# A change to a kernel

A Trainium2 kernel in Tile. Each change is traced through the code before it is run; then its result is given, and at the end why.

## The inputs

From the reference program:

~~~python
D_MODEL = 1024
BATCH = 1
SEQ = 512
DEPTH = 1
CHUNK = 64
Q_BLOCK = 128
HEAD_DIM = 64
N_HEADS_DSA = 8
N_HEADS_SB = 8
IDX_HEADS = 8
IDX_DIM = 64
TOPK_MAX = 256
N_REL_BUCKETS = 32
REL_MAX_DIST = 128
D_FF = 2816
CONV_WIDTH = 3
LN_EPS = 1e-5
DEEPNORM_ALPHA = (2.0 * DEPTH) ** 0.25
DEEPNORM_BETA = (8.0 * DEPTH) ** -0.25
WIDTH_DSA = N_HEADS_DSA * HEAD_DIM
WIDTH_SB = N_HEADS_SB * HEAD_DIM
IN_SIZES = (WIDTH_DSA, WIDTH_DSA, WIDTH_DSA, IDX_HEADS * IDX_DIM, IDX_DIM, IDX_HEADS,
            WIDTH_SB, WIDTH_SB, WIDTH_SB, D_MODEL, D_MODEL)
N_IN = sum(IN_SIZES)
IN_OFFSETS = tuple(int(o) for o in np.cumsum(IN_SIZES)[:-1])
kernel_name = 'hybrid_dsa_stickbreak_convffn_deepnorm'
_drawn_inputs = setup_inputs
def setup_inputs(seed: int = 0) -> dict:
    key = jax.random.key(seed)
    ks = jax.random.split(key, 16)
    f32 = jnp.float32
    nrm = lambda k, shape, scale: jax.random.normal(k, shape, f32) * scale
    return {
        'x': nrm(ks[0], (BATCH, SEQ, D_MODEL), 1.0),
        'rel_bias': nrm(ks[1], (N_REL_BUCKETS, N_HEADS_DSA), 0.5),
        'w_in': nrm(ks[2], (DEPTH, D_MODEL, N_IN), D_MODEL ** -0.5),
        'b_gates': nrm(ks[3], (DEPTH, 2, D_MODEL), 0.02),
        'w_branch_dsa': nrm(ks[4], (DEPTH, WIDTH_DSA, D_MODEL), WIDTH_DSA ** -0.5),
        'w_branch_sb': nrm(ks[5], (DEPTH, WIDTH_SB, D_MODEL), WIDTH_SB ** -0.5),
        'w_out': nrm(ks[6], (DEPTH, D_MODEL, D_MODEL), DEEPNORM_BETA * D_MODEL ** -0.5),
        'ln1_g': 1.0 + nrm(ks[7], (DEPTH, D_MODEL), 0.02),
        'ln1_b': nrm(ks[8], (DEPTH, D_MODEL), 0.02),
        'w_ffn_in': nrm(ks[9], (DEPTH, D_MODEL, 2 * D_FF), D_MODEL ** -0.5),
        'conv_w': nrm(ks[10], (DEPTH, CONV_WIDTH, D_FF), CONV_WIDTH ** -0.5),
        'conv_b': nrm(ks[11], (DEPTH, D_FF), 0.02),
        'w_ffn_out': nrm(ks[12], (DEPTH, D_FF, D_MODEL), DEEPNORM_BETA * D_FF ** -0.5),
        'ln2_g': 1.0 + nrm(ks[13], (DEPTH, D_MODEL), 0.02),
        'ln2_b': nrm(ks[14], (DEPTH, D_MODEL), 0.02),
    }
def setup_inputs(seed=0):
    import zlib
    import numpy as np
    out = dict(_drawn_inputs(seed))
    spreads = {}
    factors = {'rel_bias': 2.856,
     'b_gates': 33.916,
     'ln1_g': 2.73,
     'ln1_b': 2.835,
     'conv_b': 8.0,
     'ln2_g': 7.491,
     'ln2_b': 7.867}
    for name, (base, spread) in spreads.items():
        noise = np.random.default_rng([zlib.crc32(name.encode()), seed]).standard_normal(out[name].shape)
        drawn = base * np.exp(spread * noise) if base else spread * noise
        out[name] = __import__('jax').numpy.asarray(drawn.astype(out[name].dtype))
    for name, factor in factors.items():
        out[name] = (out[name] * factor).astype(out[name].dtype)
    return out
~~~

## The kernel

This version passes the check below.

~~~python
import math
from contextlib import ExitStack
import numpy as np
import concourse.bass as bass
import concourse.tile as tile
from concourse import mybir
from concourse.masks import make_identity
from concourse._compat import with_exitstack
F32 = mybir.dt.float32
F32R = mybir.dt.float32r
AF = mybir.ActivationFunctionType
ALU = mybir.AluOpType
PSUM = bass.MemoryType.PSUM
S = 512
D = 1024
DFF = 2816
H = 8
NB = 4
KC = D // 128
FC = DFF // 128
NREL = 640
ALPHA = 2.0 ** 0.25
EPS = 1e-5
NSEL = 128
BIG = 1.0e30
INVALID = -3.0e38
TAKEN = -3.3e38
OFF = {0: 0, 2: 128, 3: 512, 1: 1024}
ATT = 1280
def r32(ap):
    return ap.bitcast(F32)
class Stream:
    def __init__(self, nc, raw, ring, pieces, ahead_load, ahead_split):
        self.nc, self.raw, self.ring, self.pieces = nc, raw, ring, pieces
        self.al, self.asp = ahead_load, ahead_split
        self.loaded, self.split, self.used = {}, {}, 0
        self.nl = self.ns = 0
    def _advance(self, upto):
        nc = self.nc
        n = len(self.pieces)
        while self.nl < min(n, upto + self.al):
            key, src = self.pieces[self.nl]
            w = src.shape[-1]
            t = self.raw.tile([128, 1024], F32, tag="raw", name=f"raw_{self.nl}")
            nc.sync.dma_start(t[:, :w], src)
            self.loaded[self.nl] = (t, w)
            self.nl += 1
        while self.ns < min(n, upto + self.asp, self.nl):
            t, w = self.loaded.pop(self.ns)
            hi = self.ring.tile([128, 1024], F32R, tag="whi", name=f"whi_{self.ns}")
            lo = self.ring.tile([128, 1024], F32R, tag="wlo", name=f"wlo_{self.ns}")
            nc.scalar.activation(hi[:, :w], t[:, :w], AF.Copy)
            nc.vector.tensor_sub(lo[:, :w], t[:, :w], r32(hi[:, :w]))
            self.split[self.ns] = (hi, lo)
            self.ns += 1
    def get(self, key):
        i = self.used
        assert self.pieces[i][0] == key, (self.pieces[i][0], key)
        self._advance(i + 1)
        self.used += 1
        return self.split.pop(i)
@with_exitstack
def tile_block(ctx: ExitStack, tc: tile.TileContext, xT, xN, w_qi, w_ki, w_t, w_v, w_br, w_o, w_fi, w_fo,
               bg, cw, rel, onehot, lnp, out):
    nc = tc.nc
    def close(p):
        p.__exit__(None, None, None)
    def open_pool(name, side=None, **kw):
        c = tc.tile_pool(name=name, bufs=1, side=side, **kw)
        return c, c.__enter__()
    cst = ctx.enter_context(tc.tile_pool(name="cst", bufs=1))
    rawp = ctx.enter_context(tc.tile_pool(name="rawp", bufs=3))
    ring = ctx.enter_context(tc.tile_pool(name="ring", bufs=3))
    psA = ctx.enter_context(tc.tile_pool(name="psA", bufs=4, space=PSUM))
    psB = ctx.enter_context(tc.tile_pool(name="psB", bufs=4, space=PSUM))
    xc, xp = open_pool("xp", side="right")
    bc, bp = open_pool("bp")
    def pa(name):
        return psA.tile([128, 512], F32, tag="A", name=name)
    def pb(name):
        return psB.tile([128, 512], F32, tag="B", name=name)
    order = [(f"qi{k}", w_qi[k]) for k in range(KC)]
    order.append(("ki", w_ki))
    tchunk = [0]
    def add_t(key):
        order.append((key, w_t[tchunk[0]]))
        tchunk[0] += 1
    order += [(f"vs{g}", w_v[0, g]) for g in range(4)]
    add_t("qs0"), add_t("ks0")
    for p in range(4):
        if p < 3:
            add_t(f"qs{p+1}"), add_t(f"ks{p+1}")
        add_t(f"gb{2*p}"), add_t(f"gb{2*p+1}")
    add_t("qa0"), add_t("ka0")
    order += [(f"va{g}", w_v[1, g]) for g in range(4)]
    for p in range(4):
        order.append((f"bs{p}", w_br[1, p]))
        if p < 3:
            add_t(f"qa{p+1}"), add_t(f"ka{p+1}")
    for p in range(4):
        order.append((f"ba{p}", w_br[0, p]))
        add_t(f"ga{2*p}"), add_t(f"ga{2*p+1}")
    for f in range(FC):
        order.append((f"u{f}", w_fi[2 * f]))
        order.append((f"g{f}", w_fi[2 * f + 1]))
        if f >= 1 and f % 2 == 1:
            order.append((f"d0_{f//2}", w_fo[0, f // 2]))
    order += [(f"d1a_{i}", w_fo[1, i]) for i in range(FC // 2)]
    order += [(f"d1b_{i}", w_fo[1, i]) for i in range(FC // 2)]
    st = Stream(nc, rawp, ring, order, 3, 3)
    ident = cst.tile([128, 128], F32, name="ident")
    make_identity(nc, ident)
    first = cst.tile([128, 512], F32, name="first")
    nc.gpsimd.memset(first, 0.0)
    nc.gpsimd.affine_select(first, first, pattern=[[1, 512]], compare_op=ALU.not_equal, fill=1.0,
                            base=-383, channel_multiplier=-1)
    mhalf = cst.tile([128, 1], F32, name="mhalf")
    nc.gpsimd.memset(mhalf, -0.5)
    bgt = cst.tile([128, 16], F32, name="bgt")
    cwt = cst.tile([128, FC, 4], F32, name="cwt")
    xh, xl = [], []
    qps = [pa(f"qi_ps{n}") for n in range(4)]
    for k in range(KC):
        xr = bp.tile([128, 512], F32, tag="k", bufs=4, name=f"xr{k}")
        nc.sync.dma_start(xr, xT[k * 128:(k + 1) * 128, :])
        h = xp.tile([128, 512], F32R, tag="xh", bufs=KC, name=f"xh{k}")
        l = xp.tile([128, 512], F32R, tag="xl", bufs=KC, name=f"xl{k}")
        nc.scalar.activation(h, xr, AF.Copy)
        nc.vector.tensor_sub(l, xr, r32(h))
        xh.append(h)
        xl.append(l)
        wh, wl = st.get(f"qi{k}")
        for n in range(4):
            c = slice(n * 128, n * 128 + 128)
            nc.tensor.matmul(qps[n], wh[:, c], h, start=(k == 0), stop=False)
            nc.tensor.matmul(qps[n], wh[:, c], l, start=False, stop=False)
            nc.tensor.matmul(qps[n], wl[:, c], h, start=False, stop=(k == KC - 1))
    nc.gpsimd.dma_start(bgt, bg)
    nc.gpsimd.dma_start(cwt.rearrange("p a b -> p (a b)"), cw)
    oh = bp.tile([32, NREL], F32, tag="beta", bufs=2, name="oh")
    rb = cst.tile([32, H], F32, name="rb")
    nc.gpsimd.dma_start(oh, onehot)
    nc.gpsimd.dma_start(rb, rel)
    line = bp.tile([H, NREL], F32, tag="beta", bufs=2, name="line")
    for a, b in ((0, 512), (512, NREL)):
        ps = pb("line_ps")
        nc.tensor.matmul(ps[:H, :b - a], rb, oh[:, a:b], start=True, stop=True)
        nc.scalar.activation(line[:, a:b], ps[:H, :b - a], AF.Copy, scale=-1.0)
    s_line = nc.dram_tensor("s_line", (H, NREL), F32, kind="Internal").ap()
    s_win = nc.dram_tensor("s_win", (H, 128, 512), F32, kind="Internal").ap()
    nc.gpsimd.dma_start(s_line, line)
    nc.gpsimd.dma_start(s_win, bass.AP(tensor=s_line.tensor, offset=s_line.offset + 127,
                                       ap=[[NREL, H], [-1, 128], [1, 512]]))
    def proj_t(key, M=128):
        wh, wl = st.get(key)
        ps = pa(f"{key}_ps")
        for k in range(KC):
            c = slice(k * M, k * M + M)
            nc.tensor.matmul(ps[:M], wh[:, c], xh[k], start=(k == 0), stop=False)
            nc.tensor.matmul(ps[:M], wh[:, c], xl[k], start=False, stop=False)
            nc.tensor.matmul(ps[:M], wl[:, c], xh[k], start=False, stop=(k == KC - 1))
        return ps
    def stack_hl(ps, tag, bufs, name):
        a = bp.tile([128, 512], F32R, tag=tag, bufs=bufs, name=f"{name}a")
        b = bp.tile([128, 512], F32R, tag=tag, bufs=bufs, name=f"{name}b")
        nc.scalar.activation(a[0:64], ps[0:64], AF.Copy)
        nc.scalar.activation(b[64:128], ps[64:128], AF.Copy)
        nc.vector.tensor_sub(a[64:128], ps[0:64], r32(a[0:64]))
        nc.vector.tensor_sub(b[0:64], ps[64:128], r32(b[64:128]))
        return a, b
    def stack_dup(ps, scale, name):
        a = bp.tile([128, 2, 512], F32R, tag="q", bufs=4, name=f"{name}a")
        b = bp.tile([128, 2, 512], F32R, tag="q", bufs=4, name=f"{name}b")
        for t, own, oth in ((a, slice(0, 64), slice(64, 128)), (b, slice(64, 128), slice(0, 64))):
            nc.scalar.activation(t[own, 0], ps[own], AF.Copy, scale=scale)
            nc.vector.scalar_tensor_tensor(t[own, 1], ps[own], scale, r32(t[own, 0]), op0=ALU.mult, op1=ALU.subtract)
            nc.sync.dma_start(r32(t[oth]), r32(t[own]))
        return a, b
    def proj_v(which, name):
        pss = [pa(f"{name}_ps{i}") for i in range(NB)]
        for g in range(4):
            wh, wl = st.get(f"{which}{g}")
            for kk in range(2):
                k = 2 * g + kk
                c = slice(kk * 512, kk * 512 + 512)
                for i in range(NB):
                    r = slice(i * 128, i * 128 + 128)
                    nc.tensor.matmul(pss[i], xh[k][:, r], wh[:, c], start=(k == 0), stop=False)
                    nc.tensor.matmul(pss[i], xh[k][:, r], wl[:, c], start=False, stop=False)
                    nc.tensor.matmul(pss[i], xl[k][:, r], wh[:, c], start=False, stop=(k == KC - 1))
        vt = []
        for i in range(NB):
            v = bp.tile([128, H, 2, 64], F32R, tag="v", bufs=4, name=f"{name}{i}")
            src = pss[i].rearrange("p (h d) -> p h d", h=H)
            nc.scalar.activation(v[:, :, 0, :], src, AF.Copy)
            nc.vector.tensor_sub(v[:, :, 1, :], src, r32(v[:, :, 0, :]))
            vt.append(v)
        return vt
    qi = []
    for n in range(4):
        a = xp.tile([128, 512], F32R, tag="m", bufs=8, name=f"qi{n}a")
        b = xp.tile([128, 512], F32R, tag="m", bufs=8, name=f"qi{n}b")
        ps = qps[n]
        nc.scalar.activation(a[0:64], ps[0:64], AF.Copy)
        nc.scalar.activation(b[64:128], ps[64:128], AF.Copy)
        nc.vector.tensor_sub(a[64:128], ps[0:64], r32(a[0:64]))
        nc.vector.tensor_sub(b[0:64], ps[64:128], r32(b[64:128]))
        qi += [a, b]
    ps = proj_t("ki", M=72)
    kih = bp.tile([128, 512], F32R, tag="pt", bufs=8, name="kih")
    kil = bp.tile([128, 512], F32R, tag="pt", bufs=8, name="kil")
    wiT = bp.tile([8, 512], F32, tag="pt", bufs=8, name="wiT")
    nc.scalar.activation(wiT, ps[64:72], AF.Copy, scale=float(H) ** -0.5)
    for r in (slice(0, 64), slice(64, 128)):
        nc.scalar.activation(kih[r], ps[0:64], AF.Copy)
        nc.vector.tensor_sub(kil[r], ps[0:64], r32(kih[0:64]))
    wi = cst.tile([128, 3, H], F32, name="wi")
    ps = pb("wi_ps")
    for j in (1, 2, 3):
        nc.tensor.transpose(ps[:, (j - 1) * H:j * H], wiT[:, j * 128:j * 128 + 128], ident[:H, :H])
    nc.vector.tensor_copy(wi.rearrange("p a b -> p (a b)"), ps[:, :3 * H])
    score = {j: bp.tile([128, 128 * (j + 1)], F32, name=f"score{j}") for j in (1, 2, 3)}
    for h in range(H):
        for j in (1, 2, 3):
            N = 128 * (j + 1)
            ps = pb("dot_ps")
            r = slice(j * 128, j * 128 + 128)
            nc.tensor.matmul(ps[:, :N], qi[h][:, r], kih[:, :N], start=True, stop=False)
            nc.tensor.matmul(ps[:, :N], qi[h][:, r], kil[:, :N], start=False, stop=True)
            rl = bp.tile([128, 512], F32, tag="pt", bufs=8, name="relu")
            nc.scalar.activation(rl[:, :N], ps[:, :N], AF.Relu, scale=0.125)
            w = wi[:, j - 1, h:h + 1]
            if h == 0:
                nc.vector.tensor_scalar(score[j], rl[:, :N], w, None, op0=ALU.mult)
            else:
                nc.vector.scalar_tensor_tensor(score[j], rl[:, :N], w, score[j], op0=ALU.mult, op1=ALU.add)
    def select(j):
        N = 128 * (j + 1)
        sc = score[j]
        nc.gpsimd.memset(sc[0:64, N - 64:N], INVALID)
        for _ in range(NSEL // 8):
            m8 = bp.tile([128, 8], F32, tag="m8", bufs=2, name="m8")
            nc.vector.max(m8, sc)
            nc.vector.match_replace(sc, m8, sc, TAKEN)
        nc.vector.tensor_scalar(sc, sc, TAKEN, BIG, op0=ALU.not_equal, op1=ALU.mult)
    def attend(a, vt, h, ytmp):
        groups = (((0, 0),), ((1, 0), (3, 384)), ((2, 0),))
        pth, ptl = {}, {}
        for grp in groups:
            ps = pb("tr_ps")
            width = 0
            for i, o in grp:
                for j in range(i, NB):
                    c = OFF[j] + i * 128
                    nc.tensor.transpose(ps[:, o + (j - i) * 128:o + (j - i) * 128 + 128], a[:, c:c + 128], ident)
                width = max(width, o + 512 - 128 * i)
            th = bp.tile([128, 512], F32R, tag="pt", bufs=8, name="pth")
            tl = bp.tile([128, 512], F32R, tag="pt", bufs=8, name="ptl")
            nc.scalar.activation(th[:, :width], ps[:, :width], AF.Copy)
            nc.vector.tensor_sub(tl[:, :width], ps[:, :width], r32(th[:, :width]))
            for i, o in grp:
                pth[i] = th[:, o:o + 512 - 128 * i]
                ptl[i] = tl[:, o:o + 512 - 128 * i]
        ps = pb("av_ps")
        seq = [(i, t) for i in range(NB) for t in (pth, ptl)]
        for n, (i, t) in enumerate(seq):
            nc.tensor.matmul(ps[:, 128 * i:512], vt[i][:, h].rearrange("p a d -> p (a d)"), t[i],
                             start=(n == 0), stop=(n == len(seq) - 1))
        own = slice(64 * (h % 2), 64 * (h % 2) + 64)
        oth = slice(64 - 64 * (h % 2), 128 - 64 * (h % 2))
        tmp = bp.tile([128, 512], F32, tag="av", bufs=2, name="avt")
        nc.scalar.activation(tmp[own], ps[oth], AF.Copy)
        nc.vector.tensor_add(ytmp[own], ps[own], tmp[own])
    def finish_pair(ytmp, name):
        yh = xp.tile([128, 512], F32R, tag="y", bufs=10, name=f"{name}h")
        yl = xp.tile([128, 512], F32R, tag="y", bufs=10, name=f"{name}l")
        nc.scalar.activation(yh, ytmp, AF.Copy)
        nc.vector.tensor_sub(yl, ytmp, r32(yh))
        return yh, yl
    def sb_head(q, k, vt, h, ytmp):
        beta = bp.tile([128, ATT], F32, tag="beta", bufs=2, name="beta")
        keep = bp.tile([128, ATT + 1], F32, tag="keep", bufs=2, name="keep")
        nc.gpsimd.memset(keep[:, ATT:ATT + 1], 0.0)
        for grp in ((3,), (0, 2), (1,)):
            ps = pb("z_ps")
            o = 0
            for j in grp:
                N = 128 * (j + 1)
                for hl in range(2):
                    nc.tensor.matmul(ps[:, o:o + N], q[:, hl, j * 128:j * 128 + 128], k[:, :N],
                                     start=(hl == 0), stop=(hl == 1))
                o += N
            c = slice(OFF[grp[0]], OFF[grp[0]] + o)
            nc.scalar.activation(keep[:, c], ps[:, :o], AF.Sigmoid, scale=-0.125)
            nc.scalar.activation(beta[:, c], ps[:, :o], AF.Sigmoid, scale=0.125)
        for j in (0, 2, 3, 1):
            N = 128 * (j + 1)
            lo, hi = OFF[j], OFF[j] + N
            rev = keep[:, hi:lo:-1]
            nc.vector.tensor_tensor_scan(rev, rev, first[:, 512 - N:512][:, ::-1], 0.0, op0=ALU.mult, op1=ALU.max)
        nc.vector.tensor_mul(beta, beta, keep[:, 1:ATT + 1])
        attend(beta, vt, h, ytmp)
    def gate(key, col, pool, tag, bufs, name):
        ps = proj_t(key)
        g = pool.tile([128, 512], F32, tag=tag, bufs=bufs, name=name)
        nc.scalar.activation(g, ps, AF.Sigmoid, bias=bgt[:, col:col + 1])
        return g
    vt = proj_v("vs", "vs")
    qn = stack_dup(proj_t("qs0"), 1.0, "qs0")
    kn = stack_hl(proj_t("ks0"), "k", 4, "ks0")
    ys, m = [], []
    for p in range(4):
        q, k = qn, kn
        ytmp = bp.tile([128, 512], F32, tag="yt", bufs=2, name=f"yst{p}")
        sb_head(q[0], k[0], vt, 2 * p, ytmp)
        sb_head(q[1], k[1], vt, 2 * p + 1, ytmp)
        ys.append(finish_pair(ytmp, f"ys{p}"))
        if p < 3:
            qn = stack_dup(proj_t(f"qs{p+1}"), 1.0, f"qs{p+1}")
            kn = stack_hl(proj_t(f"ks{p+1}"), "k", 4, f"ks{p+1}")
        for n in (2 * p, 2 * p + 1):
            m.append(gate(f"gb{n}", 8 + n, xp, "m", 8, f"gb{n}"))
        if p < 3:
            select(p + 1)
    def dsa_head(q, k, vt, h, ytmp):
        win = bp.tile([128, 512], F32, tag="win", bufs=2, name="win")
        nc.gpsimd.dma_start(win, s_win[h])
        nc.gpsimd.memset(win[0:64, 448:512], BIG)
        bm = bp.tile([128, ATT + 1], F32, tag="keep", bufs=2, name="bm")
        for j in (1, 2, 3):
            N = 128 * (j + 1)
            nc.gpsimd.tensor_add(bm[:, OFF[j]:OFF[j] + N], win[:, 512 - N:512], score[j])
        lg = bp.tile([128, ATT], F32, tag="beta", bufs=2, name="lg")
        mn = bp.tile([128, NB], F32, tag="mn", bufs=2, name="mn")
        sm = bp.tile([128, NB], F32, tag="sm", bufs=2, name="sm")
        rs = bp.tile([128, NB], F32, tag="rs", bufs=2, name="rs")
        for grp in ((3,), (0, 2), (1,)):
            ps = pb("l_ps")
            o = 0
            for j in grp:
                N = 128 * (j + 1)
                for hl in range(2):
                    nc.tensor.matmul(ps[:, o:o + N], q[:, hl, j * 128:j * 128 + 128], k[:, :N],
                                     start=(hl == 0), stop=(hl == 1))
                c = slice(OFF[j], OFF[j] + N)
                b = win[:, 384:512] if j == 0 else bm[:, c]
                nc.vector.tensor_tensor_reduce(out=lg[:, c], in0=ps[:, o:o + N], in1=b, scale=1.0, scalar=3.0e38,
                                               op0=ALU.add, op1=ALU.min, accum_out=mn[:, j:j + 1])
                nc.scalar.activation(lg[:, c], lg[:, c], AF.Exp, scale=-1.0, bias=mn[:, j:j + 1],
                                     accum_out=sm[:, j:j + 1])
                o += N
        nc.vector.reciprocal(rs, sm)
        for j in range(NB):
            c = slice(OFF[j], OFF[j] + 128 * (j + 1))
            nc.vector.tensor_scalar(lg[:, c], lg[:, c], rs[:, j:j + 1], None, op0=ALU.mult)
        attend(lg, vt, h, ytmp)
    def branch(br, key, ys, p, use):
        wh, wl = st.get(f"{key}{p}")
        for nn in range(2):
            ps = pa(f"{key}_ps")
            for k in range(4):
                c = slice(nn * 512 + k * 128, nn * 512 + k * 128 + 128)
                nc.tensor.matmul(ps, wh[:, c], ys[k][0], start=(k == 0), stop=False)
                nc.tensor.matmul(ps, wh[:, c], ys[k][1], start=False, stop=False)
                nc.tensor.matmul(ps, wl[:, c], ys[k][0], start=False, stop=(k == 3))
            use(2 * p + nn, ps)
    def use_s(n, ps):
        nc.vector.tensor_mul(m[n], ps, m[n])
    qn = stack_dup(proj_t("qa0"), -0.125, "qa0")
    kn = stack_hl(proj_t("ka0"), "k", 4, "ka0")
    vt = proj_v("va", "va")
    ya = []
    for p in range(4):
        q, k = qn, kn
        ytmp = bp.tile([128, 512], F32, tag="yt", bufs=2, name=f"yat{p}")
        dsa_head(q[0], k[0], vt, 2 * p, ytmp)
        dsa_head(q[1], k[1], vt, 2 * p + 1, ytmp)
        branch(1, "bs", ys, p, use_s)
        ya.append(finish_pair(ytmp, f"ya{p}"))
        if p < 3:
            qn = stack_dup(proj_t(f"qa{p+1}"), -0.125, f"qa{p+1}")
            kn = stack_hl(proj_t(f"ka{p+1}"), "k", 4, f"ka{p+1}")
    close(bc)
    cc, cp = open_pool("cp", reuse_waits="tile")
    mh = [None] * 8
    ml = [None] * 8
    def use_a(n, ps):
        ga = cp.tile([128, 512], F32, tag="ga", bufs=2, name=f"ga{n}")
        nc.scalar.activation(ga, gps[n], AF.Sigmoid, bias=bgt[:, n:n + 1])
        nc.vector.tensor_mul(ga, ps, ga)
        nc.vector.tensor_add(ga, ga, m[n])
        mh[n] = cp.tile([128, 512], F32R, tag="mh", bufs=8, name=f"mh{n}")
        ml[n] = cp.tile([128, 512], F32R, tag="ml", bufs=8, name=f"ml{n}")
        nc.scalar.activation(mh[n], ga, AF.Copy)
        nc.vector.tensor_sub(ml[n], ga, r32(mh[n]))
    gps = {}
    for p in range(4):
        wh_wl = st.get(f"ba{p}")
        for n in (2 * p, 2 * p + 1):
            gps[n] = proj_t(f"ga{n}")
            ps = pa("ba_ps")
            wh, wl = wh_wl
            for k in range(4):
                c = slice((n % 2) * 512 + k * 128, (n % 2) * 512 + k * 128 + 128)
                nc.tensor.matmul(ps, wh[:, c], ya[k][0], start=(k == 0), stop=False)
                nc.tensor.matmul(ps, wh[:, c], ya[k][1], start=False, stop=False)
                nc.tensor.matmul(ps, wl[:, c], ya[k][0], start=False, stop=(k == 3))
            use_a(n, ps)
    close(xc)
    dc, dp = open_pool("dp", side="right", reuse_waits="tile")
    def bcast(row, tag):
        t = dp.tile([128, D], F32, tag=tag, name=f"ln{row}")
        nc.gpsimd.dma_start(t, bass.AP(tensor=lnp.tensor, offset=lnp.offset + row * D, ap=[[0, 128], [1, D]]))
        return t
    def norm_stats(r, parts):
        mv = dp.tile([128, 2], F32, tag="mv", bufs=2, name="mv")
        nc.vector.bn_aggr(mv, parts)
        rstd = dp.tile([128, 1], F32, tag="rstd", bufs=2, name="rstd")
        nc.vector.tensor_scalar(rstd, mv[:, 1:2], EPS, None, op0=ALU.add)
        nc.gpsimd.tensor_tensor(rstd, rstd, mhalf, op=ALU.pow)
        return mv, rstd
    def norm_apply(dst, r, mv, rstd, g, b, c):
        nc.vector.scalar_tensor_tensor(dst[:, c], r[:, c], mv[:, 0:1], g[:, c], op0=ALU.subtract, op1=ALU.mult)
        nc.vector.scalar_tensor_tensor(dst[:, c], dst[:, c], rstd, b[:, c], op0=ALU.mult, op1=ALU.add)
    g1, b1 = bcast(0, "lg"), bcast(1, "lb")
    x1h = dp.tile([128, KC, S], F32R, name="x1h")
    x1l = dp.tile([128, KC, S], F32R, name="x1l")
    woh, wol = [], []
    for k in range(KC):
        t = rawp.tile([128, 1024], F32, tag="raw", name=f"wo{k}")
        nc.sync.dma_start(t, w_o[k])
        hh = cp.tile([128, 1024], F32R, tag="woh", bufs=8, name=f"woh{k}")
        ll = cp.tile([128, 1024], F32R, tag="wol", bufs=8, name=f"wol{k}")
        nc.scalar.activation(hh, t, AF.Copy)
        nc.vector.tensor_sub(ll, t, r32(hh))
        woh.append(hh)
        wol.append(ll)
    x1 = []
    for j in range(NB):
        r = dp.tile([128, D], F32, tag="r", bufs=NB, name=f"r{j}")
        nc.gpsimd.dma_start(r, xN[j * 128:(j + 1) * 128, :])
        t0 = slice(j * 128, j * 128 + 128)
        parts = dp.tile([128, 2, 6], F32, tag="parts", bufs=2, name="parts")
        for nh in range(2):
            c = slice(nh * 512, nh * 512 + 512)
            ps = pb("o_ps")
            for k in range(KC):
                nc.tensor.matmul(ps, mh[k][:, t0], woh[k][:, c], start=(k == 0), stop=False)
                nc.tensor.matmul(ps, mh[k][:, t0], wol[k][:, c], start=False, stop=False)
                nc.tensor.matmul(ps, ml[k][:, t0], woh[k][:, c], start=False, stop=(k == KC - 1))
            nc.vector.scalar_tensor_tensor(r[:, c], r[:, c], ALPHA, ps, op0=ALU.mult, op1=ALU.add)
            nc.vector.bn_stats(parts[:, nh], r[:, c])
        mv, rstd = norm_stats(r, parts)
        for nh in range(2):
            c = slice(nh * 512, nh * 512 + 512)
            norm_apply(r, r, mv, rstd, g1, b1, c)
            ps = pb("xt_ps")
            for k in range(4):
                kk = nh * 4 + k
                nc.tensor.transpose(ps[:, k * 128:k * 128 + 128], r[:, kk * 128:kk * 128 + 128], ident)
            src = ps.rearrange("p (k t) -> p k t", k=4)
            nc.scalar.activation(x1h[:, nh * 4:nh * 4 + 4, t0], src, AF.Copy)
            nc.vector.tensor_sub(x1l[:, nh * 4:nh * 4 + 4, t0], src, r32(x1h[:, nh * 4:nh * 4 + 4, t0]))
        x1.append(r)
    close(cc)
    ec, ep = open_pool("ep", reuse_waits="tile")
    g2, b2 = bcast(2, "lg"), bcast(3, "lb")
    def ffn_in(w, ps, c):
        wh, wl = w
        for k in range(KC):
            kc = slice(k * 128, k * 128 + 128)
            nc.tensor.matmul(ps[:, c], wh[:, kc], x1h[:, k, c], start=(k == 0), stop=False)
            nc.tensor.matmul(ps[:, c], wh[:, kc], x1l[:, k, c], start=False, stop=False)
            nc.tensor.matmul(ps[:, c], wl[:, kc], x1h[:, k, c], start=False, stop=(k == KC - 1))
    hh, hl = [], []
    def activate(f, ups, gps_):
        u = ep.tile([128, S + 2], F32, tag="u", bufs=2, name="u")
        nc.gpsimd.memset(u[:, 0:2], 0.0)
        nc.scalar.activation(u[:, 2:S + 2], ups, AF.Copy)
        c = ep.tile([128, S], F32, tag="c", bufs=2, name="c")
        nc.vector.tensor_scalar(c, u[:, 0:S], cwt[:, f, 0:1], None, op0=ALU.mult)
        nc.vector.scalar_tensor_tensor(c, u[:, 1:S + 1], cwt[:, f, 1:2], c, op0=ALU.mult, op1=ALU.add)
        nc.vector.scalar_tensor_tensor(c, u[:, 2:S + 2], cwt[:, f, 2:3], c, op0=ALU.mult, op1=ALU.add)
        nc.scalar.activation(c, c, AF.Gelu_apprx_tanh, bias=cwt[:, f, 3:4])
        nc.vector.tensor_mul(c, gps_, c)
        a = ep.tile([128, S], F32R, tag="hh", bufs=FC, name=f"hh{f}")
        b = ep.tile([128, S], F32R, tag="hl", bufs=FC, name=f"hl{f}")
        nc.scalar.activation(a, c, AF.Copy)
        nc.vector.tensor_sub(b, c, r32(a))
        hh.append(a)
        hl.append(b)
    def ffn_out(f, w, pss, blocks):
        wh, wl = w
        c = slice((f % 2) * 512, (f % 2) * 512 + 512)
        for j in blocks:
            r = slice(j * 128, j * 128 + 128)
            nc.tensor.matmul(pss[j], hh[f][:, r], wh[:, c], start=(f == 0), stop=False)
            nc.tensor.matmul(pss[j], hh[f][:, r], wl[:, c], start=False, stop=False)
            nc.tensor.matmul(pss[j], hl[f][:, r], wh[:, c], start=False, stop=(f == FC - 1))
    full, t_lo, t_hi = slice(0, S), slice(0, 256), slice(256, 512)
    p0 = {}
    for f in range(FC):
        wu = st.get(f"u{f}")
        ups = pa("u_ps")
        if f < 1:
            ffn_in(wu, ups, t_lo)
        else:
            ffn_in(wu, ups, full)
        wg = st.get(f"g{f}")
        gps_ = pa("g_ps")
        if f < 1:
            ffn_in(wg, gps_, t_lo)
            ffn_in(wu, ups, t_hi)
            ffn_in(wg, gps_, t_hi)
        else:
            ffn_in(wg, gps_, full)
        activate(f, ups, gps_)
        if f % 2 == 1:
            if f == 1:
                p0 = {j: pb(f"d0_ps{j}") for j in range(NB)}
            wd = st.get(f"d0_{f//2}")
            ffn_out(f - 1, wd, p0, range(NB))
            ffn_out(f, wd, p0, range(NB))
    parts2 = []
    for j in range(NB):
        pt = dp.tile([128, 2, 6], F32, tag="parts2", bufs=NB, name="parts2")
        nc.vector.scalar_tensor_tensor(x1[j][:, 0:512], x1[j][:, 0:512], ALPHA, p0[j], op0=ALU.mult, op1=ALU.add)
        nc.vector.bn_stats(pt[:, 0], x1[j][:, 0:512])
        parts2.append(pt)
    def finish(j, ps):
        r = x1[j]
        nc.vector.scalar_tensor_tensor(r[:, 512:1024], r[:, 512:1024], ALPHA, ps, op0=ALU.mult, op1=ALU.add)
        nc.vector.bn_stats(parts2[j][:, 1], r[:, 512:1024])
        mv, rstd = norm_stats(r, parts2[j])
        for nh in range(2):
            c = slice(nh * 512, nh * 512 + 512)
            norm_apply(r, r, mv, rstd, g2, b2, c)
            nc.sync.dma_start(out[j * 128:(j + 1) * 128, c], r[:, c])
    for tag, blocks in (("a", (0, 1, 2)), ("b", (3,))):
        p1 = {j: pa(f"d1_ps{j}") for j in blocks}
        for i in range(FC // 2):
            wd = st.get(f"d1{tag}_{i}")
            ffn_out(2 * i, wd, p1, blocks)
            ffn_out(2 * i + 1, wd, p1, blocks)
        for j in blocks:
            finish(j, p1[j])
    close(ec)
    close(dc)
def _buckets():
    starts = [0, 1, 2, 3, 4, 5, 6, 7, 8, 12, 16, 23, 32, 46, 64, 91]
    m = np.zeros((32, NREL), np.float32)
    for u in range(NREL):
        rel = u - (S - 1)
        b = max(i for i, s in enumerate(starts) if s <= abs(rel))
        m[b + (16 if rel > 0 else 0), u] = 1.0
    return m
def _layout(inp):
    c = np.ascontiguousarray
    def chunk(w, a, n=128):
        return w[:, a:a + n].reshape(-1, 128, n).transpose(1, 0, 2).reshape(128, -1)
    x, w_in = inp["x"][0], inp["w_in"][0]
    o = np.cumsum([0, 512, 512, 512, 512, 64, 8, 512, 512, 512, 1024, 1024])
    qa, ka, va, qi, ki, _, qs, ks, vs, ga, gb = (int(v) for v in o[:11])
    t = [(qs, 0), (ks, 0)]
    for p in range(4):
        if p < 3:
            t += [(qs, p + 1), (ks, p + 1)]
        t += [(gb, 2 * p), (gb, 2 * p + 1)]
    t += [(qa, 0), (ka, 0)]
    for p in range(3):
        t += [(qa, p + 1), (ka, p + 1)]
    t += [(ga, n) for n in range(8)]
    w_v = [w_in[:, a:a + 512].reshape(4, 2, 128, 512).transpose(0, 2, 1, 3).reshape(4, 128, 1024) for a in (vs, va)]
    w_br = []
    for w in (inp["w_branch_dsa"][0], inp["w_branch_sb"][0]):
        w_br.append(w.reshape(4, 128, 4, 2, 128).transpose(2, 1, 3, 0, 4).reshape(4, 128, 1024))
    fi = inp["w_ffn_in"][0]
    w_fi = [chunk(fi, (f // 2) * 128 + (f % 2) * DFF) for f in range(2 * FC)]
    w_fo = inp["w_ffn_out"][0].reshape(FC // 2, 2, 128, 2, 512).transpose(3, 0, 2, 1, 4).reshape(2, FC // 2, 128, 1024)
    cw = np.concatenate([inp["conv_w"][0], inp["conv_b"]], 0)
    return [
        ("xT", c(x.T)),
        ("xN", c(x)),
        ("w_qi", c(w_in[:, qi:qi + 512].reshape(KC, 128, 512))),
        ("w_ki", c(chunk(w_in, ki, 72))),
        ("w_t", c(np.stack([chunk(w_in, a + 128 * n) for a, n in t]))),
        ("w_v", c(np.stack([np.stack(list(w)) for w in (w_v[0], w_v[1])]))),
        ("w_br", c(np.stack(w_br))),
        ("w_o", c(inp["w_out"][0].reshape(KC, 128, 1024))),
        ("w_fi", c(np.stack(w_fi))),
        ("w_fo", c(w_fo)),
        ("bg", c(inp["b_gates"][0].reshape(16, 128).T)),
        ("cw", c(cw.reshape(4, FC, 128).transpose(2, 1, 0).reshape(128, 4 * FC))),
        ("rel", c(inp["rel_bias"])),
        ("onehot", _buckets()),
        ("lnp", c(np.stack([inp["ln1_g"][0], inp["ln1_b"][0], inp["ln2_g"][0], inp["ln2_b"][0]]))),
    ]
def kernel(**inputs):
    import concourse.bacc as _bacc
    import concourse.tile as _tile
    from concourse import mybir as _mybir
    from concourse.bass_utils import run_bass_kernel_spmd as _run
    nc = _bacc.Bacc("TRN2", target_bir_lowering=False, num_devices=1)
    arrays, args = {}, []
    for name, a in _layout({k: np.asarray(v) for k, v in inputs.items()}):
        arrays[f"in_{name}_dram"] = a
        args.append(nc.dram_tensor(f"in_{name}_dram", a.shape, _mybir.dt.from_np(a.dtype), kind="ExternalInput").ap())
    args.append(nc.dram_tensor("out_0_dram", (S, D), F32, kind="ExternalOutput").ap())
    with _tile.TileContext(nc) as tc:
        tile_block(tc, *args)
    r = _run(nc, [arrays], core_ids=[0])
    return r.results[0]["out_0_dram"].reshape(1, S, D)
~~~

## The check

Each version is built for the chip and then run in the instruction-level simulator with its race detector on. The run must end, and the outputs must be finite and agree with the reference within bounds. A version can fail by a data race, a semaphore race, a deadlock, NaN or inf, wrong values, a read of memory that it has not written, or a refusal by the build. The simulator fills memory that was never written with NaN and refuses most reads of bytes that still belong to an earlier tile. Tile gives a tile its slot at its first write; tiles of one tag take their slots in the order in which the code first writes them, while other ready work may be reordered; a deadlock over slots is found when the kernel is built.

## Change 1, to the kernel above

~~~diff
--- before.py
+++ after.py
@@ -25,13 +25,16 @@
 BIG = 1.0e30
 INVALID = -3.0e38
 TAKEN = -3.3e38
+POOL_LO = ()
 OFF = {0: 0, 2: 128, 3: 512, 1: 1024}
 ATT = 1280
 def r32(ap):
     return ap.bitcast(F32)
 class Stream:
-    def __init__(self, nc, raw, ring, pieces, ahead_load, ahead_split):
+    def __init__(self, nc, raw, ring, pieces, ahead_load, ahead_split, place=None, lo_on_pool=()):
         self.nc, self.raw, self.ring, self.pieces = nc, raw, ring, pieces
+        self.place = {} if place is None else place
+        self.lo_on_pool = set(lo_on_pool)
         self.al, self.asp = ahead_load, ahead_split
         self.loaded, self.split, self.used = {}, {}, 0
         self.nl = self.ns = 0
@@ -47,10 +50,15 @@
             self.nl += 1
         while self.ns < min(n, upto + self.asp, self.nl):
             t, w = self.loaded.pop(self.ns)
-            hi = self.ring.tile([128, 1024], F32R, tag="whi", name=f"whi_{self.ns}")
-            lo = self.ring.tile([128, 1024], F32R, tag="wlo", name=f"wlo_{self.ns}")
+            key = self.pieces[self.ns][0]
+            if key in self.place:
+                hi, lo = self.place[key](key)
+            else:
+                hi = self.ring.tile([128, 1024], F32R, tag="whi", name=f"whi_{self.ns}")
+                lo = self.ring.tile([128, 1024], F32R, tag="wlo", name=f"wlo_{self.ns}")
             nc.scalar.activation(hi[:, :w], t[:, :w], AF.Copy)
-            nc.vector.tensor_sub(lo[:, :w], t[:, :w], r32(hi[:, :w]))
+            eng = nc.gpsimd if key in self.lo_on_pool else nc.vector
+            eng.tensor_sub(lo[:, :w], t[:, :w], r32(hi[:, :w]))
             self.split[self.ns] = (hi, lo)
             self.ns += 1
     def get(self, key):
@@ -100,14 +108,17 @@
     for p in range(4):
         order.append((f"ba{p}", w_br[0, p]))
         add_t(f"ga{2*p}"), add_t(f"ga{2*p+1}")
+    order += [(f"wo{k}", w_o[k]) for k in range(KC)]
     for f in range(FC):
         order.append((f"u{f}", w_fi[2 * f]))
         order.append((f"g{f}", w_fi[2 * f + 1]))
         if f >= 1 and f % 2 == 1:
             order.append((f"d0_{f//2}", w_fo[0, f // 2]))
     order += [(f"d1a_{i}", w_fo[1, i]) for i in range(FC // 2)]
-    order += [(f"d1b_{i}", w_fo[1, i]) for i in range(FC // 2)]
-    st = Stream(nc, rawp, ring, order, 3, 3)
+    again = (0, 1, 2, 7)
+    order += [(f"d1b_{i}", w_fo[1, i]) for i in again]
+    place = {}
+    st = Stream(nc, rawp, ring, order, 3, 3, place, POOL_LO)
     ident = cst.tile([128, 128], F32, name="ident")
     make_identity(nc, ident)
     first = cst.tile([128, 512], F32, name="first")
@@ -320,8 +331,8 @@
             kn = stack_hl(proj_t(f"ks{p+1}"), "k", 4, f"ks{p+1}")
         for n in (2 * p, 2 * p + 1):
             m.append(gate(f"gb{n}", 8 + n, xp, "m", 8, f"gb{n}"))
-        if p < 3:
-            select(p + 1)
+        if p > 0:
+            select(p)
     def dsa_head(q, k, vt, h, ytmp):
         win = bp.tile([128, 512], F32, tag="win", bufs=2, name="win")
         nc.gpsimd.dma_start(win, s_win[h])
@@ -382,6 +393,11 @@
             kn = stack_hl(proj_t(f"ka{p+1}"), "k", 4, f"ka{p+1}")
     close(bc)
     cc, cp = open_pool("cp", reuse_waits="tile")
+    def place_wo(key):
+        return (cp.tile([128, 1024], F32R, tag="woh", bufs=8, name=f"{key}h"),
+                cp.tile([128, 1024], F32R, tag="wol", bufs=8, name=f"{key}l"))
+    for k in range(KC):
+        place[f"wo{k}"] = place_wo
     mh = [None] * 8
     ml = [None] * 8
     def use_a(n, ps):
@@ -423,45 +439,49 @@
         nc.vector.scalar_tensor_tensor(dst[:, c], r[:, c], mv[:, 0:1], g[:, c], op0=ALU.subtract, op1=ALU.mult)
         nc.vector.scalar_tensor_tensor(dst[:, c], dst[:, c], rstd, b[:, c], op0=ALU.mult, op1=ALU.add)
     g1, b1 = bcast(0, "lg"), bcast(1, "lb")
-    x1h = dp.tile([128, KC, S], F32R, name="x1h")
-    x1l = dp.tile([128, KC, S], F32R, name="x1l")
-    woh, wol = [], []
-    for k in range(KC):
-        t = rawp.tile([128, 1024], F32, tag="raw", name=f"wo{k}")
-        nc.sync.dma_start(t, w_o[k])
-        hh = cp.tile([128, 1024], F32R, tag="woh", bufs=8, name=f"woh{k}")
-        ll = cp.tile([128, 1024], F32R, tag="wol", bufs=8, name=f"wol{k}")
-        nc.scalar.activation(hh, t, AF.Copy)
-        nc.vector.tensor_sub(ll, t, r32(hh))
-        woh.append(hh)
-        wol.append(ll)
-    x1 = []
+    wo = [st.get(f"wo{k}") for k in range(KC)]
+    x1 = [dp.tile([128, D], F32, tag="r", bufs=NB, name=f"r{j}") for j in range(NB)]
     for j in range(NB):
-        r = dp.tile([128, D], F32, tag="r", bufs=NB, name=f"r{j}")
-        nc.gpsimd.dma_start(r, xN[j * 128:(j + 1) * 128, :])
+        nc.sync.dma_start(x1[j], xN[j * 128:(j + 1) * 128, :])
+    qc, qp = open_pool("qp", side="right", reuse_waits="tile")
+    x1h = qp.tile([128, KC, S], F32R, name="x1h")
+    x1l = qp.tile([128, KC, S], F32R, name="x1l")
+    def out_proj(j):
         t0 = slice(j * 128, j * 128 + 128)
-        parts = dp.tile([128, 2, 6], F32, tag="parts", bufs=2, name="parts")
+        pss = []
         for nh in range(2):
             c = slice(nh * 512, nh * 512 + 512)
             ps = pb("o_ps")
             for k in range(KC):
-                nc.tensor.matmul(ps, mh[k][:, t0], woh[k][:, c], start=(k == 0), stop=False)
-                nc.tensor.matmul(ps, mh[k][:, t0], wol[k][:, c], start=False, stop=False)
-                nc.tensor.matmul(ps, ml[k][:, t0], woh[k][:, c], start=False, stop=(k == KC - 1))
-            nc.vector.scalar_tensor_tensor(r[:, c], r[:, c], ALPHA, ps, op0=ALU.mult, op1=ALU.add)
+                nc.tensor.matmul(ps, mh[k][:, t0], wo[k][0][:, c], start=(k == 0), stop=False)
+                nc.tensor.matmul(ps, mh[k][:, t0], wo[k][1][:, c], start=False, stop=False)
+                nc.tensor.matmul(ps, ml[k][:, t0], wo[k][0][:, c], start=False, stop=(k == KC - 1))
+            pss.append(ps)
+        return pss
+    def first_norm(j, pss):
+        r = x1[j]
+        parts = dp.tile([128, 2, 6], F32, tag="parts", bufs=2, name="parts")
+        for nh in range(2):
+            c = slice(nh * 512, nh * 512 + 512)
+            nc.vector.scalar_tensor_tensor(r[:, c], r[:, c], ALPHA, pss[nh], op0=ALU.mult, op1=ALU.add)
             nc.vector.bn_stats(parts[:, nh], r[:, c])
         mv, rstd = norm_stats(r, parts)
         for nh in range(2):
-            c = slice(nh * 512, nh * 512 + 512)
-            norm_apply(r, r, mv, rstd, g1, b1, c)
+            norm_apply(r, r, mv, rstd, g1, b1, slice(nh * 512, nh * 512 + 512))
+    def turn(j):
+        t0 = slice(j * 128, j * 128 + 128)
+        for nh in range(2):
             ps = pb("xt_ps")
             for k in range(4):
                 kk = nh * 4 + k
-                nc.tensor.transpose(ps[:, k * 128:k * 128 + 128], r[:, kk * 128:kk * 128 + 128], ident)
+                nc.tensor.transpose(ps[:, k * 128:k * 128 + 128], x1[j][:, kk * 128:kk * 128 + 128], ident)
             src = ps.rearrange("p (k t) -> p k t", k=4)
             nc.scalar.activation(x1h[:, nh * 4:nh * 4 + 4, t0], src, AF.Copy)
             nc.vector.tensor_sub(x1l[:, nh * 4:nh * 4 + 4, t0], src, r32(x1h[:, nh * 4:nh * 4 + 4, t0]))
-        x1.append(r)
+    for j in range(NB):
+        first_norm(j, out_proj(j))
+        if j >= 1:
+            turn(j - 1)
     close(cc)
     ec, ep = open_pool("ep", reuse_waits="tile")
     g2, b2 = bcast(2, "lg"), bcast(3, "lb")
@@ -489,38 +509,48 @@
         nc.vector.tensor_sub(b, c, r32(a))
         hh.append(a)
         hl.append(b)
-    def ffn_out(f, w, pss, blocks):
+    def ffn_out(f, w, pss, blocks, start, stop):
         wh, wl = w
         c = slice((f % 2) * 512, (f % 2) * 512 + 512)
         for j in blocks:
             r = slice(j * 128, j * 128 + 128)
-            nc.tensor.matmul(pss[j], hh[f][:, r], wh[:, c], start=(f == 0), stop=False)
+            nc.tensor.matmul(pss[j], hh[f][:, r], wh[:, c], start=start, stop=False)
             nc.tensor.matmul(pss[j], hh[f][:, r], wl[:, c], start=False, stop=False)
-            nc.tensor.matmul(pss[j], hl[f][:, r], wh[:, c], start=False, stop=(f == FC - 1))
+            nc.tensor.matmul(pss[j], hl[f][:, r], wh[:, c], start=False, stop=stop)
     full, t_lo, t_hi = slice(0, S), slice(0, 256), slice(256, 512)
+    w0 = [st.get("u0"), st.get("g0"), st.get("u1")]
+    ps0 = [pa("u_ps"), pa("g_ps"), pa("u_ps")]
+    for w, ps in zip(w0, ps0):
+        ffn_in(w, ps, t_lo)
+    turn(NB - 1)
+    for w, ps in zip(w0, ps0):
+        ffn_in(w, ps, t_hi)
     p0 = {}
     for f in range(FC):
-        wu = st.get(f"u{f}")
-        ups = pa("u_ps")
-        if f < 1:
-            ffn_in(wu, ups, t_lo)
+        if f == 0:
+            ups, gps_ = ps0[0], ps0[1]
         else:
-            ffn_in(wu, ups, full)
-        wg = st.get(f"g{f}")
-        gps_ = pa("g_ps")
-        if f < 1:
-            ffn_in(wg, gps_, t_lo)
-            ffn_in(wu, ups, t_hi)
-            ffn_in(wg, gps_, t_hi)
-        else:
-            ffn_in(wg, gps_, full)
+            if f == 1:
+                ups = ps0[2]
+            else:
+                ups = pa("u_ps")
+                ffn_in(st.get(f"u{f}"), ups, full)
+            gps_ = pa("g_ps")
+            ffn_in(st.get(f"g{f}"), gps_, full)
         activate(f, ups, gps_)
         if f % 2 == 1:
             if f == 1:
                 p0 = {j: pb(f"d0_ps{j}") for j in range(NB)}
             wd = st.get(f"d0_{f//2}")
-            ffn_out(f - 1, wd, p0, range(NB))
-            ffn_out(f, wd, p0, range(NB))
+            ffn_out(f - 1, wd, p0, range(NB), f == 1, False)
+            ffn_out(f, wd, p0, range(NB), False, f == FC - 1)
+    close(qc)
+    wc, wp = open_pool("wp", side="right", reuse_waits="tile")
+    def place_d1(key):
+        return (wp.tile([128, 1024], F32R, tag="dh", bufs=4, name=f"{key}h"),
+                wp.tile([128, 1024], F32R, tag="dl", bufs=4, name=f"{key}l"))
+    for i in (3, 4, 5, 6):
+        place[f"d1a_{i}"] = place_d1
     parts2 = []
     for j in range(NB):
         pt = dp.tile([128, 2, 6], F32, tag="parts2", bufs=NB, name="parts2")
@@ -536,14 +566,21 @@
             c = slice(nh * 512, nh * 512 + 512)
             norm_apply(r, r, mv, rstd, g2, b2, c)
             nc.sync.dma_start(out[j * 128:(j + 1) * 128, c], r[:, c])
-    for tag, blocks in (("a", (0, 1, 2)), ("b", (3,))):
-        p1 = {j: pa(f"d1_ps{j}") for j in blocks}
-        for i in range(FC // 2):
-            wd = st.get(f"d1{tag}_{i}")
-            ffn_out(2 * i, wd, p1, blocks)
-            ffn_out(2 * i + 1, wd, p1, blocks)
-        for j in blocks:
-            finish(j, p1[j])
+    p1 = {j: pa(f"d1_ps{j}") for j in range(3)}
+    kept = {}
+    for i in range(FC // 2):
+        kept[i] = st.get(f"d1a_{i}")
+        ffn_out(2 * i, kept[i], p1, range(3), i == 0, False)
+        ffn_out(2 * i + 1, kept[i], p1, range(3), False, i == FC // 2 - 1)
+    p1[3] = pa("d1_ps3")
+    last = (10, 9, 8, 3, 4, 5, 6) + again
+    for n, i in enumerate(last):
+        wd = st.get(f"d1b_{i}") if i in again else kept[i]
+        ffn_out(2 * i, wd, p1, (3,), n == 0, False)
+        ffn_out(2 * i + 1, wd, p1, (3,), False, n == len(last) - 1)
+    for j in range(NB):
+        finish(j, p1[j])
+    close(wc)
     close(ec)
     close(dc)
 def _buckets():
@@ -606,7 +643,7 @@
         arrays[f"in_{name}_dram"] = a
         args.append(nc.dram_tensor(f"in_{name}_dram", a.shape, _mybir.dt.from_np(a.dtype), kind="ExternalInput").ap())
     args.append(nc.dram_tensor("out_0_dram", (S, D), F32, kind="ExternalOutput").ap())
-    with _tile.TileContext(nc) as tc:
+    with _tile.TileContext(nc, schedule_with_timeline_sim=True) as tc:
         tile_block(tc, *args)
     r = _run(nc, [arrays], core_ids=[0])
     return r.results[0]["out_0_dram"].reshape(1, S, D)
~~~

### Trace

1. The hunks, in order.
   - `Stream` gains `place` and `lo_on_pool`; `POOL_LO` is empty.
   - `_advance` may take its hi/lo tiles from `place`.
   - `order` gains `wo0..7` after `ga7`; `d1b` shrinks to 0, 1, 2, 7.
   - `select` moves one trip later.
   - `place_wo` supplies `cp` tiles for wo.
   - x1 loads move to the sync queue; `x1h`/`x1l` move to a new right pool `qp`; the output projection is split into `out_proj`, `first_norm`, `turn`.
   - `ffn_out` takes explicit flags; u0, g0 and u1 are fetched together, with `turn(3)` between their halves.
   - `qp` closes and `wp` opens for d1a_3..6; the final loops keep weights.
   - `TileContext` gets `schedule_with_timeline_sim=True`.

2. Is the dictionary shared? `{} if place is None else place` keeps the caller's empty dictionary, so later insertions are seen. `key in self.lo_on_pool` is never true, so every lo stays on the Vector engine, with the same operands as before.

3. Are the placements registered in time? `get` of index i splits up to index i+3. `wo0` is first split at `get("ba3")`, with ga6, ga7 and wo0 the three pieces after ba3. `place["wo…"]` is filled before that loop starts. `d1a_2` is split at `get("d0_10")`, before `place_d1` exists, and goes to the ring; `d1a_3` is split at `get("d1a_0")`, after it exists. So exactly 3, 4, 5, 6 land in `wp`, filling four buffers of `dh` and `dl`. Both lists agree with the code.

4. Key order: after `ga7`, gets run wo0..wo7, u0, g0, u1, then g1, d0_0, u2, g2, u3, g3, d0_1. `order` has u0, g0, u1, g1, d0_0, and then the same sequence. At the end come d1a_0..10 and d1b_0, 1, 2, 7, the order of `again`. No assertion is hit.

5. Space with `xp` and `cp` both open is close, so in bytes. cst: 512+2048+32+64+352+32+96 = 3136. rawp is 12288 and ring 24576. xp: 16384+16384+16384+20480 = 69632. cp: 4096+16384+16384+32768+32768 = 102400. The sum is 212032, under about 208 KiB, and this change alters none of these terms. Later, dp (about 25 KB) plus qp or wp (32768) replaces the earlier dp; with ep at about 98 KB the total is near 196 KB. `dp` still receives new tags after `qp` opens on top of it; `cst` likewise receives `wi` after `rawp`, `ring` and `bp` are open.

6. Can u0, g0 and u1, held together in a ring of three, deadlock? `get("u0")` emits the split of g1, `get("g0")` that of d0_0, `get("u1")` that of u2. g1's hi tile needs a slot held by u0, g0 or u1. The first is freed after u0's `t_hi` matmuls, which read `x1h[:, :, 256:512]`, and its last quarter is written by `turn(NB - 1)`. The code places those Scalar copies after g1's split. Held strictly to code order, the Scalar engine would wait for itself: split g1, then u0's `t_hi`, then the copy of `turn(3)`.

7. That order is not imposed. g1's tile gets its slot at its first write, so without a slot its split is not ready, while the copies of `turn(3)` are ready work and may go first. The same holds for g1's lo and the `x1l` subtraction on the Vector engine. `turn(3)` needs two B banks, `first_norm(3)` and the identity; none comes from g1, d0_0 or u2. Its input x1[3] comes from mh/ml, wo and the xN load. The raw tiles of g1, d0_0, u2 follow the splits of u0, g0, u1, already done. The tag order inside `whi`/`wlo` does not touch `turn(3)`, which writes no tile of those tags. The cycle does not close, although this is the narrowest spot.

8. Do the kept ring weights survive? By `get("d1a_10")` the ring holds 8, 9, 10, and splits of d1b_0, 1, 2 have been emitted although `kept[8]`, `kept[9]`, `kept[10]` are read later. Those later reads count as readers, so the slots are held. The closing loop begins with 10, 9, 8, which need only hh/hl and `p1[3]`; each frees a slot before any d1b tile is needed. d1b_7 takes a slot freed next. `kept[7]` is never read in that loop, as 7 is in `again`. `last` covers 10, 9, 8, 3, 4, 5, 6, 0, 1, 2, 7: eleven of eleven.

9. PSUM slots. A: `ps0` takes three, f=1's `g_ps` the fourth, and `activate(0)` returns two before f=2. At the end d1_ps0..2 plus d1_ps3 make four, with u_ps and g_ps of f=21 released by `activate(21)`. B: out_proj takes two per j and turn two; all are drained before `d0_ps` holds four from f=1. No B tile is asked for afterwards.

10. Accumulation flags. p0 starts at f=0 (`f == 1` in the call) and stops at f=21. p1[0..2] start at i=0 and stop at i=10; p1[3] starts at n=0, i=10, and stops at n=10. In `ps0` the `t_hi` group's start falls in the bank where `t_lo` lies. Per the Trainium skill's page on PSUM, a start clears bits over the bank and not data; `t_lo` is complete by then, so its columns 0:256 stay.

11. Are `x1h` columns written before read? `t_lo` reads tokens 0:256, from turn(0) and turn(1). turn(2) runs at j=3 and turn(3) before `t_hi`. All 512 tokens are present.

12. Reuse of memory. `close(cc)` precedes turn(3), which touches x1 (dp), x1h/x1l (qp) and `ident` (cst), nothing in cp. `close(qc)` follows the last `ffn_in`; `wp` writes carry `reuse_waits="tile"`, so they wait for those matmuls. `bcast(2, "lg")` overwrites g1 after `first_norm(3)`, its last reader.

13. `select(p)` for p=1, 2, 3 still covers scores 1..3 once each, before any `dsa_head`. `finish(j)` follows all of d1 but reads p1[j] and x1[j] unchanged; `parts2` column 0 is written earlier.

14. xN through `nc.sync` into x1 is a plain load with no cast. It waits for xp's readers; the ga/ba matmuls it waits on use weights loaded earlier, so the queue makes no cycle. The body that accepts `schedule_with_timeline_sim` is not printed and gives no finding.

15. Weighing. No certain fault remains. The riskiest access is the split of g1 ahead of `turn(3)`, closed by slots being given at first write while other ready work may go ahead; the ring kept for 8, 9, 10 is closed by `last` starting with them. A build deadlock at step 6 is the residual risk. The forecast is a pass.

Verdict before the run: it passes the check (chance of passing: 80 in 100).

### Result

The version passed the check.

## Why change 1 passed

A near version deadlocked:

~~~text
DeadlockException: Deadlock detected!
Tile whi_60_3531 (needed by I-3533, InstActivation from kernel.py::59) is waiting for a slot of tag 'whi' of pool 'ring' (bufs=3); all of that tag's slots are held by whi_57_3413, whi_58_3419, whi_59_3471.
Tile ln2_3892 (needed by I-3893, InstDMACopy from kernel.py::429) is waiting for a slot of tag 'lg' of pool 'dp' (bufs=1); all of that tag's slots are held by ln0_3525.
Tile ln3_3894 (needed by I-3895, InstDMACopy from kernel.py::429) is waiting for a slot of tag 'lb' of pool 'dp' (bufs=1); all of that tag's slots are held by ln1_3527.
[cut]
~~~

From that version to this one:

~~~diff
--- before.py
+++ after.py
@@ -34,5 +34,5 @@
     def __init__(self, nc, raw, ring, pieces, ahead_load, ahead_split, place=None, lo_on_pool=()):
         self.nc, self.raw, self.ring, self.pieces = nc, raw, ring, pieces
-        self.place = place or {}
+        self.place = {} if place is None else place
         self.lo_on_pool = set(lo_on_pool)
         self.al, self.asp = ahead_load, ahead_split
~~~

The riskiest point is whether `Stream` sees placements added after it was built. `place = {}` is empty when passed to `Stream`; `place[f"wo{k}"] = place_wo` fills it later. `self.place = {} if place is None else place` keeps that same dictionary, so wo0 to wo7 get `cp` tiles, eight per tag.

The near version had `self.place = place or {}`. By Python's rule an empty dictionary is false, so `Stream` kept a private one that nothing fills, and every wo split fell to `ring`, three slots per tag. Counting `order`, wo0 is piece 57: whi_57, whi_58 and whi_59 are wo0, wo1 and wo2, and whi_60 is wo3, as the message lists.

Each `out_proj(j)` reads all eight pieces, and wo0 is read again up to j = 3. wo3 needs a slot for `out_proj(0)`, while wo0 to wo2 keep theirs until `out_proj(3)`, and `out_proj(3)` gets no B bank before `first_norm(0)` has read the finished `out_proj(0)`, since `out_proj(0)` and `out_proj(1)` fill all four: a cycle. ln2 and ln3 wait behind it, because `first_norm` never finishes with ln0 and ln1.

The kernel before the change gave wo its own `cp` tiles directly. The same line also steers d1a_3 to d1a_6 into `wp`; a failure there was not run.

On a chip. No chip run of this version is shown, and a pass in the simulator leaves that open.

The trace in hindsight. Step 2 decided it, with step 3: the caller's empty dictionary is kept, and both sets of keys are entered before their splits. The recount of the byte sum 212032, the splits at `get("ba3")` and `get("d0_10")`, the ring contents 8, 9, 10 and the eleven entries of `last` agrees with the code.

The pass settles the doubt of steps 6 and 7: the build found an order in which `turn(NB - 1)` goes ahead of g1's split. It also settles that the builder accepts `schedule_with_timeline_sim=True`, whose body step 14 noted as not printed.

To carry over. When a container is passed in empty and filled later, check that the receiver keeps that same object; `or {}` replaces an empty one. Then count the slots of the pool its entries would otherwise fall into.
